# A change to a kernel

A Trainium2 kernel in raw Bass. Each change is traced through the code before it is run; then its result is given, and at the end why.

## The inputs

From the reference program:

~~~python
D_MODEL = 1024
BATCH = 1
SEQ = 512
DEPTH = 1
GRID_W = 64
CTX_LEN = 256
SSD_EXPAND = 2
D_INNER = SSD_EXPAND * D_MODEL
SSD_HEADDIM = 64
SSD_HEADS = D_INNER // SSD_HEADDIM
SSD_GROUPS = 4
SSD_STATE = 128
SSD_CONV = 5
SSD_CHUNK = 128
D_BC = SSD_GROUPS * SSD_STATE
D_XBC = D_INNER + 2 * D_BC
POOL_WINDOWS = (2, 4, 8, 16)
POOL_WIDTH = D_MODEL
POOL_GROUPS = len(POOL_WINDOWS)
POOL_GROUP_DIM = POOL_WIDTH // POOL_GROUPS
IN_SPLITS = (D_INNER, D_INNER + D_XBC, D_INNER + D_XBC + 2 * SSD_HEADS,
             D_INNER + D_XBC + 2 * SSD_HEADS + POOL_WIDTH)
IN_COLS = IN_SPLITS[-1] + 2 * D_MODEL
MOE_GROUPS = 4
MOE_EXPERTS_PER_GROUP = 8
MOE_EXPERTS = MOE_GROUPS * MOE_EXPERTS_PER_GROUP
MOE_TOP_K = 2
D_EXPERT = 512
MOE_BLOCK = 256
DEEPNORM_ALPHA = (2.0 * DEPTH) ** 0.25
DEEPNORM_BETA = (8.0 * DEPTH) ** -0.25
NORM_EPS = 1e-5
HEAD_DIM = 64
ATTN_HEADS = 8
ATTN_WIDTH = ATTN_HEADS * HEAD_DIM
ROPE_DIM = HEAD_DIM // 4
ROPE_THETA = 500000.0
HG_HEADS = 4
def setup_inputs(seed=0):
    out = dict(first_inputs(seed))
    for name, value in second_inputs(seed + 1).items():
        if name != "x":
            out[name + "_2"] = value
    return out
def setup_inputs(seed=0):
    import zlib
    import numpy as np
    out = dict(_drawn_inputs(seed))
    spreads = {}
    factors = {'ctx': 3.192,
     'conv_b': 4.468,
     'd_skip': 3.529,
     'b_router_group': 4.961,
     'b_router_expert': 6.749,
     'ffn1_norm_2': 5.463,
     'mix_norm_2': 3.493,
     'q_norm_2': 8.0,
     'k_norm_2': 8.0,
     'hg_out_norm_2': 7.486,
     'ffn2_norm_2': 7.761}
    for name, (base, spread) in spreads.items():
        noise = np.random.default_rng([zlib.crc32(name.encode()), seed]).standard_normal(out[name].shape)
        drawn = base * np.exp(spread * noise) if base else spread * noise
        out[name] = __import__('jax').numpy.asarray(drawn.astype(out[name].dtype))
    for name, factor in factors.items():
        out[name] = (out[name] * factor).astype(out[name].dtype)
    return out
~~~

## The kernel

This version passes the check below. Parts that the changes do not touch are left out, as marked.

~~~python
from contextlib import ExitStack
import numpy as np
import concourse.bass as bass
from concourse import mybir
F32 = mybir.dt.float32
FR = mybir.dt.float32r
I32 = mybir.dt.int32
U32 = mybir.dt.uint32
ALU = mybir.AluOpType
ACT = mybir.ActivationFunctionType
AX = mybir.AxisListType
ALPHA = 2.0 ** 0.25
# ... lines 13 to 20 left out
NHL = 5
# ... lines 22 to 38 left out
NPC = _n
PR_DTB, PR_ALOG, PR_SKIP, PR_RB = 0, 64, 128, 160
NPR = 196
# ... lines 42 to 64 left out
NKM = _n
# ... lines 66 to 93 left out
        self.of = {}
# ... lines 95 to 98 left out
        self.of[key] = i
# ... lines 100 to 120 left out
class Plan:
    def __init__(self, events):
        self.keys = [(key, kind) for what, key, kind in events if what == "take"]
        self.slot, self.before, self.half, self.half_before = [], [], [], []
        self.taken, self.done, self.lends, self.backs = {}, {}, [], []
        self.index = {key: n for n, (key, _kind) in enumerate(self.keys)}
        self.raw_free, self.half_free = [(i, None) for i in range(NRAW)], [(i, None) for i in range(NHL)]
# ... lines 128 to 184 left out
class ExpertTiles:
# ... lines 186 to 188 left out
        self.at, self.before, had = at, [], {}
# ... lines 190 to 238 left out
    def part(self, h):
        n, p = self.part_of[h]
        i = h % NHL
        return self.halves[:, i, 0, :], self.halves[:, i, 1, :], self.raw(n)[:, 1024 * p:1024 * p + 1024], n
    def hi(self, act, end):
        while self.hi_made < end:
# ... lines 245 to 247 left out
            if h >= NHL:
                act.wait_ge(*self.pe_out.when(("part", h - NHL)))
# ... lines 250 to 270 left out
        self.place, self.before, self.opened, self.numbers = {}, {}, {}, {}
# ... lines 272 to 311 left out
    def __init__(self, pe_out, dve_out, act_out, gathered, scattered, kept=None):
        self.kept = kept
        self.pe_out, self.dve_out, self.act_out = pe_out, dve_out, act_out
# ... lines 315 to 321 left out
        self.nc, self.I, self.source, self.slots, self.halves = nc, I, source, slots, halves
# ... lines 323 to 405 left out
            if self.plan.keys[n][1] == "quad":
                self.quads.ready(act, *self.plan.keys[n][0])
            else:
                act.wait_ge(*self.loads[self.plan.slot[n]].when(n))
            if self.plan.half_before[n] is not None:
                act.wait_ge(*self.pe_out.when(("used", self.plan.half_before[n])))
            self.nc.scalar.activation(hi, raw, ACT.Copy).then_inc(*self.w_hi.next(n))
    def lo(self, dve, *key, taken=False, itself=False):
        while self.lo_made < (self.upto(key) if itself else self.end(key, taken)):
            n = self.lo_made
            self.lo_made += 1
            if self.plan.keys[n][1] not in ("split", "quad"):
                continue
            hi, lo, raw = self.views(n)
            dve.wait_ge(*self.w_hi.when(n))
            self.nc.vector.tensor_tensor(lo, raw, hi.bitcast(F32), ALU.subtract).then_inc(*self.w_lo.next(n))
def build(nc, I, outT, counted):
    first = counted is None
    counted = counted or {}
    made = {}
    ctx = ExitStack()
    with ctx:
        def sem(name):
            return ctx.enter_context(nc.semaphore(name))
        def signal(name, step=1):
            made[name] = Signal(sem(name), counted.get(name, {}), step)
            return made[name]
        psum = Banks([ctx.enter_context(nc.psum_tensor(f"bank{i}", [128, 512], F32)) for i in range(8)],
                     counted.get("banks", {}))
        pe, dve, act, pool, sp = (Engine(e) for e in (nc.tensor, nc.vector, nc.scalar, nc.gpsimd, nc.sync))
        pe_out, dve_out, act_out, pool_out = (signal(n) for n in ("pe_out", "dve_out", "act_out", "pool_out"))
        w_hi, w_lo = signal("w_hi"), signal("w_lo")
        w_load = [signal(f"w_load{i}", 16) for i in range(NRAW)]
        w_early = [signal(f"w_early{i}", 16) for i in range(NMORE)]
        x_load = [signal(f"x_load{i}", 16) for i in range(8 + NPAIR)]
        x_hi, x_lo = signal("x_hi"), signal("x_lo")
        params_in, consts_in, x_again, ctx_in = (signal(n, 16) for n in ("params_in", "consts_in", "x_again", "ctx_in"))
        sel_in = signal("sel_in", 16)
        swap_in = [signal(f"swap_in{i}", 16) for i in range(2)]
        q_load = [signal(f"q_load{i}", 16) for i in range(6)]
        q_sum = [signal(f"q_sum{i}", 16) for i in range(6)]
        x_in = [signal(f"x_in{i}", 16) for i in range(2)]
        spilled = [signal(f"spilled{i}", 16) for i in range(2)]
        z_in = [signal(f"z_in{i}", 16) for i in range(2)]
        yz_out = [signal(f"yz_out{i}", 16) for i in range(2)]
        fetched = [signal(f"fetched{i}", 16) for i in range(4)]
        h2_out, tables_in, scattered, result_out = (signal(n, 16) for n in ("h2_out", "tables_in", "scattered", "result_out"))
        counts_in = signal("counts_in", 16)
        yz_in = [signal(f"yz_in{i}", 16) for i in range(6)]
        gathered = [signal(f"gathered{i}", 16) for i in range(2)]
        y_in = [signal(f"y_in{i}", 16) for i in range(4)]
        arena = ctx.enter_context(nc.sbuf_tensor("arena", [128, WORDS], F32))
        base = nc.sbuf_base - 4 * WORDS
        at = [0]
        def place(name, shape, dt=F32, off=None):
            w = 1
            for x in shape[1:]:
                w *= x
            o_ = at[0] if off is None else off
            w = (w + 7) // 8 * 8
            if off is None:
                at[0] += w
            assert o_ + w <= WORDS, (name, o_ + w)
            return nc.alloc_sbuf_tensor_at(name, shape, dt, offset=base + 4 * o_)
        cur = [0]
        def here(name, shape, dt=F32):
            w = 1
            for x in shape[1:]:
                w *= x
            t_ = place(name, shape, dt, off=cur[0])
            cur[0] += (w + 7) // 8 * 8
            return t_
        def phase(start):
            cur[0] = start
        ZD = nc.dram_tensor("z_scratch", (16, 128, 512), F32, kind="Internal").ap()
        GD = nc.dram_tensor("g_scratch", (16, 128, 512), F32, kind="Internal").ap()
        UD = nc.dram_tensor("u_scratch", (4, 128, 4, 256), F32, kind="Internal").ap()
        YZD = nc.dram_tensor("yz_scratch", (16, 128, 512), F32, kind="Internal").ap()
        H2 = nc.dram_tensor("h2_scratch", (512, 1024), F32, kind="Internal").ap()
        YD = nc.dram_tensor("y_scratch", (1024, 1024), F32, kind="Internal").ap()
# ... lines 486 to 498 stand in the diff
        gi = place("gi", [128, 4, 8], U32)
        vi = place("vi", [128, 4, 8], U32)
        eidi = place("eidi", [128, NOV + 1], I32)
        ix = place("ix", [128, 2, NBLK], U32)
        ixs = place("ixs", [128, 2, NBLK], U32)
        WROW, WROWS = (place("WROW" + p, [128, NBLK]) for p in ("", "S"))
        eids = place("eids", [128, 32], I32)
        SQ = place("SQ", [128, 512])
        RA = place("RA", [128, 512])
        TMP_AT = at[0]
        TMP = [place(f"tmp{i}", [128, 512]) for i in range(6)]
        DEC = at[0]
        dec = place("dec", [128, 6, 64])
        acs2 = place("acs2", [128, 4, 2, 64])
        acs = acs2[:, :, 0, :]
        src = place("src", [128, 4, 64])
        eacs = place("eacs", [128, 4, 64])
        tw = place("tw", [128, 4, 64])
        etot = place("etot", [128, 4, 64])
        cw = place("cw", [128, 2, 64])
        ats = place("ats", [128, 512], FR)
        oneh = place("oneh", [128, 64, 1], FR)
        DEC_END = at[0]
        W0 = at[0]
        XT = place("XT", [128, 8, 512])
        W1 = at[0]
        phase(W1)
# ... lines 526 to 535 stand in the diff
        Y = here("Y", [128, 4, 512])
        SQ3 = here("SQ3", [128, 512])
        XS = here("XS", [128, 4, 512])
        BT = here("BT", [128, 512])
        CTt = here("CTt", [128, 512])
        Bt = here("Bt", [128, 4, 128])
        CBT = here("CBT", [128, 512])
        XC = here("XC", [128, 2, 512])
        Bc = here("Bc", [128, 2, 128])
        ST = [here(f"ST{d}", [128, 512]) for d in range(2)]
        XCW = here("XCW", [128, 2, 512])
        CA.append(here("CA2", [128, 776]))
        dg = here("dg", [128, 8])
        coef = here("coef", [128, 4, 8])
        FB = [here(f"FB{i}", [128, 512]) for i in range(2)]
        SC = here("SC", [128, 8, 32])
        assert cur[0] <= W0 + 4096 + 8192
        E4 = [[TMP[0], TMP[1]], [TMP[2], TMP[3]]]
        SE = [TMP[2], TMP[3]]
        DG = TMP[2]
        MROW = XCW[:, 0, :]
        TQ = [TMP[4], TMP[5]]
# ... lines 558 to 564 stand in the diff
        UU = [[here(f"U{i}{p}", [128, 4, 256], FR) for p in "hl"] for i in range(2)]
        phase(AT)
        YPh = here("YPh", [128, 8, 512], FR)
        YPl = here("YPl", [128, 8, 512], FR)
        DD = [[here(f"D{i}{p}", [128, 2, 512], FR) for p in "hl"] for i in range(2)]
        EARLY_YZ, SPARE = 6, 3
        phase(AT + 8192)
        YZB = [here(f"YZB{i}", [128, 512]) for i in range(EARLY_YZ)]
        phase(AT + 8192)
        YHs = here("YHs", [128, SPARE, 512], FR)
        YLs = here("YLs", [128, SPARE, 512], FR)
        phase(AT + 8192)
        MGs = here("MGs", [128, 4, 2, 512], FR)
        phase(AT)
        MGt = here("MGt", [128, 4, 2, 512], FR)
        MG = [(MGs if k < 4 else MGt)[:, k % 4, :, :] for k in range(8)]
        phase(W1 + 2048)
        HR = here("HR", [128, 4, 1024])
# ... lines 583 to 593 stand in the diff
        pairs.append(here("pair3", [128, 2048]))
        assert cur[0] <= AT + 8192
        phase(AT + 8192)
        pairs = [here(f"pair{i}", [128, 2048]) for i in range(2)] + pairs
        XGs = place("XGs", [128, 4, 128], off=W1)[:, :, :]
        GTs_last = XG[0][:, 0:256].rearrange("p (k n) -> p k n", k=2)
        GTs = place("GTs", [128, 2, 128], off=EARLY_YI + 512)[:, :, :]
        ht_pairs = [place(f"ht_pair{i}", [128, 2048], off=HT_AT + 2048 * i) for i in range(4)]
        tmp_pair = place("tmp_pair", [128, 2048], off=TMP_AT + 1024)
# ... lines 603 to 610 stand in the diff
        TTl = here("TTl", [128, 3, 4, 256], FR)
        quad_slots = [here(f"quad{i}", [128, 1024])[:, :] for i in range(4)]
        quad_slots += [place(f"quad{i}", [128, 1024], off=DEC + 1024 * (i - 4))[:, :] for i in (4, 5)]
        BS = place("BS", [128, 8, 512], off=W1 + 2048)
        phase(W1)
# ... lines 616 to 622 stand in the diff
        AL = here("AL", [128, 1280])
        CS = here("CS", [128, 2, 512])
        PT = [here(f"PT{i}", [128, 4, 128]) for i in range(2)]
        MS = [here(f"ms{i}", [128, 8]) for i in range(3)]
        PB = [TMP[0], TMP[1], here("PB2", [128, 512])]
        AL_AT = [0, 128, 384, 768]
        SWAPPED = [TMP[5], PB[2]]
        phase(DEC)
        GG, EX, ATT, HGB = (here("hg" + n_, [128, 512])[:, :] for n_ in "abcd")
        RN = here("RN", [128, 512])
        assert cur[0] <= DEC_END
        phase(DEC)
        RC = here("RC", [128, 4, 512])
        assert cur[0] <= DEC_END
        phase(DEC)
        PICK = here("PICK", [128, 512], FR)
        YOh, YOl = (here("YO" + p, [128, 8, 128], FR) for p in "hl")
        assert cur[0] <= DEC_END
        phase(DEC)
        IDR = here("IDR", [128, 384], FR)
        SHIFT = [IDR[:, 128:384], IDR[:, 0:256]]
        ZZ = here("ZZ", [128, 8, 64])
        RR = here("RR", [128, 1024])
        MU_STD = here("MU_STD", [128, 512])
        assert cur[0] <= DEC_END
        QS = [EX, GG]
        QD, KD, KW, FF = TMP[2][:, :], TMP[3][:, :], TMP[4][:, :], TMP[5][:, :]
        KWT = RA[:, :].rearrange("p (t n) -> p t n", t=4)
        REC = SQ[:, :]
        SS = [CS[:, i // 4, (i % 4) * 128:(i % 4 + 1) * 128] for i in range(8)]
        phase(AT2)
        MXh = here("MXh", [128, 8, 512], FR)
        MXl = here("MXl", [128, 8, 512], FR)
        ro = [0]
        def rc(*shape):
            w = 1
            for x in shape:
                w *= x
            v = rt[:, ro[0]:ro[0] + w]
            ro[0] += w
            assert ro[0] <= 5500
            if len(shape) == 2:
                return v.rearrange("p (a b) -> p a b", a=shape[0])
            if len(shape) == 3:
                return v.rearrange("p (a b c) -> p a b c", a=shape[0], b=shape[1])
            return v
        lg, g8, gm, m32, lm, vm = rc(4, 36), rc(4, 8), rc(4, 8), rc(4, 32), rc(4, 32), rc(4, 8)
        OH, ohs, ga, ex, wt = rc(4, 2, 32), rc(4, 32), rc(4, 1), rc(4, 2), rc(4, 8)
        cnt, ove, send, sst, t32, eid, rk = rc(32), rc(32), rc(32), rc(32), rc(32), rc(NOV + 1), rc(4, 32)
        X, Y_, Q, R1, BL = rc(4, 2), rc(4, 2), rc(4, 2), rc(4, 2), rc(4, 2)
        PRD = rc(4, 2, 32)
        earlier = rc(5, 32)
        LE = rc(NOV, 32)
        SBA = rc(8, 128)
        SBB = rc(8, 2, NBLK)
        fl = rc(2, NBLK)
        em = rc(2, NBLK)
        SBW = rc(8, NBLK)
        GWB = rc(128)[0:36, :]
        bgv, slv, pbi, hi15, bgs, dia, tsl, esl = (rc(32) for _i in range(8))
        hn, scol, SL = rc(1), rc(1), rc(4, 2)
        RANK = rc(128)
        ixf = rc(2, NBLK)
        ROW0 = rc(4, 128)
        aa = TMP[5][:, 0:384].rearrange("p (t h) -> p t h", t=6)
        dtr, ab, e_, u_, l_ = (TMP[i][:, 0:384] for i in range(5))
        hgb = sm[:, 0:16].rearrange("p (k j) -> p k j", j=2)
        hg_, hb_ = hgb[:, :, 0], hgb[:, :, 1]
        ag_, ab_ = sm[:, 16:24], sm[:, 24:32]
        gw = sm[0:64, 72:74]
        lw = sm[:, 16:40]
        dc = sm[:, 40:48]
        gn_, bn_ = sm[:, 48:56], sm[:, 56:64]
        rtok = sm[:, 64:72]
        tok31 = sm[:, 74:75]
        mm, transpose = nc.tensor.matmul, nc.tensor.transpose
        activation = nc.scalar.activation
        tensor_tensor, tensor_scalar = nc.vector.tensor_tensor, nc.vector.tensor_scalar
        scalar_tensor_tensor = nc.vector.scalar_tensor_tensor
        def K(name, w=128, p=128):
            return km[0:p, KM[name]:KM[name] + w]
        def C(name, i, w=1):
            return pc[:, PC[name] + i:PC[name] + i + w]
# ... lines 706 to 714 left out
        ring = Weights(nc, I, lambda k: resolve(I, k),
                       [raw[:, i, :] for i in range(NRAW)] + [early[:, i, :] for i in range(NMORE)], HLB,
# ... lines 717 to 729 left out
        def keep_busy(bank, n):
            for _i in range(n):
                ins = mm(bank[:, :], K("ident"), km[:, 0:512], start=True, stop=True)
# ... lines 733 to 768 left out
        def pe_start():
# ... lines 770 to 782 left out
            pe.wait_ge(*consts_in.when("pr"))
# ... lines 784 to 868 left out
        def pe_scan(gap):
# ... lines 870 to 880 left out
            pe.wait_ge(*consts_in.when("pr"))
            pe.wait_ge(*act_out.when("dtc"))
            for i in range(6):
                ins = transpose(bank[:, i * 64:(i + 1) * 64], CA[0][0:64, cols(i)], K("ident", 64, 64))
# ... lines 885 to 909 left out
            def place_chunk(kind, xc):
                ca = CA[PLACE[xc]]
# ... lines 912 to 916 left out
            for g in range(4):
# ... lines 918 to 957 left out
                for step in range(4):
                    cs_ = (step, 3 - step)
                    for d in range(2):
                        bank = psum.take(pe, ("off", g, step, d))
# ... lines 962 to 965 left out
                        mm(bank[:, :], CTt[:, cols(cs_[d])], ST[d][:, :], start=True, stop=True).then_inc(
                            *pe_out.next(("off", g, step, d)))
# ... lines 968 to 978 left out
                    for d in range(2):
                        psum.give(("off", g, step, d), dve_out, ("tq", g, step, d))
# ... lines 981 to 1210 left out
        def first_ranks(p):
            return km[:, KM["ident"] + 64 * (p % 2):KM["ident"] + 64 * (p % 2) + 32]
# ... lines 1213 to 1227 left out
        def pe_experts(tiles, psum, S, blocks):
# ... lines 1229 to 1255 left out
            def small_gate_up(j):
                pe.wait_ge(*S.act_out.when(("xg", j, 0)))
                bank = psum.take(pe, ("gu", j))
                for a in range(2):
                    n0, gate = tiles.whole(pe, j, "eg", a, 4)
                    n1, up = tiles.whole(pe, j, "eu", a, 4)
                    for kk in range(4):
                        k = 4 * a + kk
                        x = XGs[:, k % 4, 64 * (k // 4):64 * (k // 4) + 64]
# ... lines 1265 to 1752 left out
        def act_start():
            s = KM["sel"]
            nc.scalar.dma_start(km[:, s:NKM], I["km"][:, s:NKM]).then_inc(*sel_in.next("sel"))
            act.wait_ge(*params_in.when("pc"))
# ... lines 1757 to 1770 left out
            nc.scalar.dma_start(km[:, 0:s], I["km"][:, 0:s]).then_inc(*consts_in.next("km"))
            nc.scalar.dma_start(pr[:, :], I["pr"]).then_inc(*consts_in.next("pr"))
# ... lines 1773 to 1784 left out
        def act_scan(gap):
            ring.hi(act, "wdt", 0)
            act.wait_ge(*pe_out.when("dt"))
            activation(CA[0][0:64, 0:512], psum["dt"][0:64, :], ACT.Copy).then_inc(*act_out.next("dt"))
            act.wait_ge(*pe_out.when("dtc"))
            activation(CA[0][0:64, 512:768], psum["dtc"][0:64, 0:256], ACT.Copy).then_inc(*act_out.next("dtc"))
# ... lines 1791 to 1800 left out
            activation(sm[:, 0:64], pr[:, PR_ALOG:PR_ALOG + 64], ACT.Exp).then_inc(*act_out.next("alog"))
# ... lines 1802 to 1811 left out
            act.wait_ge(*consts_in.when("pr"))
            activation(ats[:, :], psum["ats"][:, :], ACT.Copy).then_inc(*act_out.next("ats"))
            for i in range(2):
                p = slice(64 * i, 64 * i + 64)
                activation(oneh[p, :, 0], km[p, KM["ident"] + 64 * i:KM["ident"] + 64 * i + 64], ACT.Copy).then_inc(
# ... lines 1817 to 1831 left out
            for g in range(4):
                made = []
                for kind, xc in ORDER[g]:
# ... lines 1835 to 1840 left out
                    activation(CB[i][:, 2:514], psum[("conv", xc)][:, :], ACT.Copy).then_inc(*act_out.next(("in", xc)))
                    n = 512
                    if kind != "c":
                        n = 770
                        act.wait_ge(*pe_out.when(("convc", xc)))
                        activation(CB[i][:, 516:772], psum[("convc", xc)][:, 0:256], ACT.Copy).then_inc(
# ... lines 1847 to 1850 left out
                    ca = CA[PLACE[xc]][:, 0:n]
# ... lines 1852 to 2024 left out
        def act_experts(tiles, psum, S, blocks):
            def turn_in(j):
                if j:
                    act.wait_ge(*S.pe_out.when(("eu", j - 1, 3)))
                if tiles.small[j]:
                    act.wait_ge(*S.pe_out.when(("xg", j, 0)))
                    activation(XGs, psum[("xg", j, 0)][:, :].rearrange("p (k n) -> p k n", k=4), ACT.Copy).then_inc(
                        *S.act_out.next(("xg", j, 0)))
                    return
                for q in range(2):
                    if S.kept and j == 0 and q == 1:
                        tiles.hi(act, NHL)
# ... lines 2037 to 2381 left out
        def dve_modulation(blocks):
            dve.wait_ge(*pe_out.when(("turned", blocks[-1])))
            for b in blocks:
                tensor_tensor(mod[:, 4 * b:4 * b + 4, :],
                              psum[("turned", blocks[0])][:, 8 * b:8 * b + 8].rearrange("p (c j) -> p c j", j=2),
                              bc(pc[:, PC["b_ada"] + 4 * b:PC["b_ada"] + 4 * b + 4], 2), ALU.add).then_inc(
# ... lines 2388 to 2393 left out
        def dve_modulation_later():
            for b in range(4, 12):
                for a in range(4):
                    yield
                    if a == 3:
                        dve.wait_ge(*pe_out.when(("turned", b)))
                        tensor_tensor(mod[:, 4 * b:4 * b + 4, :],
                                      psum[("turned", b)][:, 0:8].rearrange("p (c j) -> p c j", j=2),
                                      bc(pc[:, PC["b_ada"] + 4 * b:PC["b_ada"] + 4 * b + 4], 2), ALU.add).then_inc(
# ... lines 2403 to 2429 left out
        def dve_start():
            nc.vector.memset(SC[:, :, :], 0.0).then_inc(*dve_out.next("sc0"))
            dve.wait_ge(*params_in.when("pc"))
# ... lines 2433 to 2454 left out
            for i in range(2):
                nc.vector.memset(CB[i][:, :], 0.0).then_inc(*dve_out.next("pad"))
# ... lines 2457 to 2478 left out
        def dve_scan(gap):
# ... lines 2480 to 2484 left out
            dve.wait_ge(*consts_in.when("pr"))
            tensor_tensor(dtr.rearrange("p (t h) -> p t h", t=6), psum["dtT"][:, 0:384].rearrange("p (t h) -> p t h", t=6),
                          pr[:, PR_DTB:PR_DTB + 64].unsqueeze(1).to_broadcast([128, 6, 64]), ALU.add).then_inc(
# ... lines 2488 to 2549 left out
            for g in range(4):
                made = []
                for kind, xc in ORDER[g]:
                    ring.lo(dve, "wxbc", xc, taken=True)
                    m = chunks.index((kind, xc))
                    ca, cb = CA[PLACE[xc]], CB[m % 2]
# ... lines 2556 to 2602 left out
                tensor_tensor(coef[:, :, :], coef[:, :, :],
                              pr[:, PR_SKIP + 8 * g:PR_SKIP + 8 * g + 8].unsqueeze(1).to_broadcast([128, 4, 8]),
# ... lines 2605 to 2612 left out
                for step in range(4):
                    cs_ = (step, 3 - step)
                    if step < 3:
# ... lines 2616 to 2620 left out
                        for d in range(2):
                            dve.wait_ge(*pe_out.when(("off", g, step, d)))
# ... lines 2623 to 2632 left out
                    for d in range(2):
                        dve.wait_ge(*pe_out.when(("off", g, step, d)))
                        if step:
                            dve.wait_ge(*pool_out.when(("y", g, step - 1, d)))
                        tensor_tensor(r8(TQ[d][:, :]), r8(psum[("off", g, step, d)][:, :]),
# ... lines 2638 to 2641 left out
                for h in range(8):
# ... lines 2643 to 2649 left out
                    if g == 3 and h in (3, 5, 7):
                        dve.wait_ge(*pe_out.when(("off", 3, 3, 1)))
# ... lines 2652 to 2802 left out
        def dve_router():
# ... lines 2804 to 2821 left out
            tensor_tensor(lg, psum["lgT"][:, 0:144].rearrange("p (t n) -> p t n", t=4),
                          pr[:, PR_RB:PR_RB + 36].unsqueeze(1).to_broadcast([128, 4, 36]), ALU.add).then_inc(
# ... lines 2824 to 2878 left out
            for b in range(2, OVB + 1):
# ... lines 2880 to 2884 left out
                else:
                    tensor_tensor(esl, km[:, KM["iota"] + 1:KM["iota"] + 33], pbi, ALU.subtract).then_inc(*dve_out.next())
# ... lines 2887 to 3473 left out
        def pool_scan():
            pool.wait_ge(*dve_out.when("sq0"))
            gating = iter(())
            for g in range(4):
                made = None
                for kind, xc in ORDER[g] + [(None, None)]:
                    next(gating, None)
                    if made and made[0] != "x":
# ... lines 3482 to 3484 left out
                        nc.gpsimd.tensor_copy(BT[:, :] if made[0] == "b" else CTt[:, :],
                                              CA[PLACE[made[1]]][:, 0:512]).then_inc(*pool_out.next((made[0] + "t", g)))
# ... lines 3487 to 3689 left out
        nc.sync.dma_start(pc[:, :], I["pc"]).then_inc(*params_in.next("pc"))
# ... lines 3691 to 3714 left out
        tiles = ExpertTiles(nc, [j > 1 and j % 2 == 0 for j in range(32)], weights,
                            raw_pairs + [p[:, :] for p in pairs + ht_pairs + [tmp_pair, dec_pair]],
                            [0, 1, *others_at, *15 * [0, 1, 4, 5, *others_at], 2, 3],
                            HLB, x_load, x_hi, x_lo, pe_out, kept=True)
# ... lines 3719 to 3747 left out
        S = Signals(pe_out, dve_out, act_out, gathered, scattered, kept=31)
# ... lines 3749 to 3757 left out
        engines = (pe, dve, act, pool, sp)
# ... lines 3759 to 3762 left out
        with nc.If(nov > 0):
# ... lines 3764 to 3776 left out
            tiles2 = ExpertTiles(nc, [False] * NOV, theirs, raw_pairs, 3 * NOV * [0, 1], HLB, o_load, o_hi, o_lo, o_pe)
# ... lines 3778 to 3841 left out
        table.update(tiles=ring.events, banks=psum.of, o_banks=psum2.of)
        assert first or table == counted, [n for n in table if table[n] != counted[n]]
# ... lines 3844 to 3863 left out
def _constants():
# ... lines 3865 to 3867 left out
    km = np.zeros((128, NKM), f)
    def put(name, a):
        a = np.asarray(a, f)
        km[:, KM[name]:KM[name] + a.shape[1]] = a
# ... lines 3872 to 3881 left out
    km[:, KM["mF"]:KM["mF"] + 128] = (n >= m).astype(np.uint32).view(f)
# ... lines 3883 to 3895 left out
    km[:, KM["hgm"]:KM["hgm"] + 128] = np.where((m // 64 == n // 64) & (m <= n), 1, 0).astype(np.uint32).view(f)
# ... lines 3897 to 3925 left out
    return {"km": km, "cs": cs, "al": c(al), "rst": c(rst), "pm": c(pm), "rc": rc}
def _lay_out(x):
# ... lines 3928 to 3930 left out
    pc = [_cols(a["b_ada"][0]), _cols(a["b_gate"][0]),
# ... lines 3932 to 3937 left out
    pr = np.concatenate([a["dt_bias"].reshape(-1), a["a_log"].reshape(-1), a["d_skip"].reshape(-1),
# ... lines 3939 to 3942 left out
    r = {
        "pc": np.ascontiguousarray(np.concatenate(pc, axis=1)),
        "pr": np.ascontiguousarray(np.broadcast_to(pr[None], (128, NPR))),
# ... lines 3946 to 3972 left out
~~~

## The check

Each version is built for the chip and then run in the instruction-level simulator with its race detector on. The run must end, and the outputs must be finite and agree with the reference within bounds. A version can fail by a data race, a semaphore race, a deadlock, NaN or inf, wrong values, a read of memory that it has not written, or a refusal by the build. The simulator fills memory that was never written with NaN and refuses most reads of bytes that still belong to an earlier tile.

## Change 1, to the kernel above

~~~diff
--- before.py
+++ after.py
@@ -486,13 +486,13 @@
         H2_BY_HALF = H2.rearrange("(i p) (h n) -> p i h n", p=128, h=2)
         H2_HALVES, YD_HALVES = (t.rearrange("r (h n) -> (r h) n", h=2) for t in (H2, YD))
         raw = place("raw", [128, NRAW, 1024])
+        HLB = place("HLB", [128, NHL, 2, 1024], FR)
+        km = place("km", [128, NKM])
+        pc = place("pc", [128, NPC])
+        pr = place("pr", [128, NPR])
         HT_AT = at[0]
         HTh = place("HTh", [128, 8, 512], FR)
         HTl = place("HTl", [128, 8, 512], FR)
-        km = place("km", [128, NKM])
-        pr = place("pr", [128, NPR])
-        HLB = place("HLB", [128, NHL, 2, 1024], FR)
-        pc = place("pc", [128, NPC])
         mod = place("mod", [128, 48, 2])
         sm = place("sm", [128, 80])
         wk = place("wk", [128, 4, 2])
@@ -526,10 +526,11 @@
         CTX = here("CTX", [128, 8, 256])
         early = here("early", [128, NMORE, 1024])
         phase(W0 + 4096 + 8192)
+        CB = [here(f"CB{i}", [128, 776]) for i in range(2)]
+        CA = [here(f"CA{i}", [128, 776]) for i in range(2)]
         HCh = here("HCh", [128, 8, 256], FR)
         HCl = here("HCl", [128, 8, 256], FR)
-        CB = [here(f"CB{i}", [128, 776]) for i in range(2)]
-        CA = [here(f"CA{i}", [128, 776]) for i in range(2)]
+        phase(cur[0] + 16)
         YZT = [here(f"YZT{i}", [128, 512]) for i in range(2)]
         SQ2 = here("SQ2", [128, 512])
         phase(W0)
@@ -558,7 +559,8 @@
         ZB = [SQ2, RA]
         phase(W1)
         ACC = here("ACC", [128, 8, 512])
-        AT = cur[0]
+        AT = cur[0] + 48
+        phase(AT)
         YL_ = here("YL_", [128, 8, 512], FR)
         YH = here("YH", [128, 8, 512], FR)
         phase(W0)
@@ -583,11 +585,12 @@
         rt = here("rt", [128, 5500])
         LGT = here("LGT", [36, 512])
         assert cur[0] <= AT + 8192
-        phase(W1)
+        phase(W1 + 16)
         XGh, XGl = (here("XG" + p, [128, 8, 128], FR) for p in "hl")
         XG = [here(f"XG{i}", [128, 1024]) for i in range(2)]
         YO = [here(f"YO{i}", [128, 1024]) for i in range(2)]
         pairs = [here("pair2", [128, 2048])]
+        phase(cur[0] + 16)
         EARLY_YI = cur[0]
         GT = here("GT", [128, 512])
         GTh, GTl = (here("GT" + p, [128, 4, 128], FR) for p in "hl")
@@ -603,8 +606,8 @@
         dec_pair = place("dec_pair", [128, 2048], off=DEC)
         phase(W1)
         YI = here("YI", [128, 4, 2, 1024])
-        assert cur[0] == EARLY_YI
-        phase(W1)
+        assert cur[0] <= EARLY_YI
+        phase(W1 + 32)
         FA = here("FA", [128, 6, 2, 512], FR)
         FAh, FAl = FA[:, :, 0, :], FA[:, :, 1, :]
         TTh = here("TTh", [128, 3, 4, 256], FR)
@@ -616,7 +619,8 @@
         HV = here("HV", [128, 4, 512])
         MX = here("MX", [128, 8, 512])
         RST = here("RST", [128, 512])
-        AT2 = cur[0]
+        AT2 = cur[0] + 48
+        phase(AT2)
         QT = here("QT", [128, 4, 512])
         KT = here("KT", [128, 4, 512])
         VV = here("VV", [128, 4, 512])
~~~

### Trace

1. The diff, hunk by hunk.
   - Hunk 1: `HLB`, `km`, `pc`, `pr` move ahead of `HT_AT`; `HTh` and `HTl` follow.
   - Hunk 2: `CB` and `CA` go before `HCh`/`HCl`, and `YZT`, `SQ2` move up 16 words.
   - Hunk 3: `AT` gains 48 words, with a `phase(AT)`.
   - Hunk 4: the expert buffers start at `W1 + 16`, and 16 more words precede `EARLY_YI`.
   - Hunk 5: the `YI` assert becomes `<=`; `FA` starts at `W1 + 32`.
   - Hunk 6: `AT2` gains 48 words, with a `phase(AT2)`.
   - No instruction, semaphore, PSUM bank or shape changes.

2. Hunk 1. `place` rounds every size up to 8 words, so a permutation keeps the sum and `mod` starts where it did. `ht_pairs` use `off=HT_AT + 2048 * i`, i = 0..3, which is 8192 words. `HTh` and `HTl` take 4096 each and directly follow `HT_AT`, so these views still cover exactly those two. The other addresses taken from `at[0]` (`TMP_AT`, `DEC`, `W0`, `W1`) do not move. This closes.

3. Hunk 2, relative to `W0` (`W1` = 4096). The start is 12288.
   - Old: `HCh` 12288..14336, `HCl` ..16384, `CB` ..17936, `CA` ..19488, `YZT` 19488.
   - New: `CB` 12288..13840, `CA` ..15392, `HCh` ..17440, `HCl` ..19488, `YZT` 19504..20528, `SQ2` ..21040.
   Does the scan layout from `W0` reach `CB`? Sum: Y 2048, SQ3 2560, XS 4608, BT/CTt/Bt/CBT 6656, XC 7680, Bc 7936, ST 8960, XCW 9984, CA2 10760, dg and coef 10800, FB 11824, SC 12080. That is below 12288. `CB` is cleared in `dve_start` by `memset(CB[i][:, :], 0.0)` under its own name, so the pads are written.

4. Hunk 3. `AT` = 8192 + 48 = 8240. `YL_` is 8240..12336 and `YH` is 12336..16432. Previously `YH` lay exactly on `HCh`/`HCl`; now it lies on `CB`, `CA` and part of `HCh`, and `YL_` reaches 48 words into `CB[0]`. Can `YH` be written while the convolution still uses `CB`/`CA`? The writers of `YH` are left out.
   `YL_` already lay on scan buffers (`XCW`, `CA2`, `FB`, part of `ST`). The six `YZB` loads formerly lay on `CB`/`CA`, 16384..19456, and so must have followed their last reads. If `YH` is made from reloaded `YZB` data, it follows too. That source is not printed, so the question remains partly open.

5. `YZB` is now 16432..19504, and `YZT` starts at 19504, so they touch without overlap. That accounts for the 16 added words. `YZB` now covers most of `HCh` and all of `HCl`, whose last readers are the context convolution inputs. ScalarE copies `psum[("convc", xc)]` after `pe_out.when(("convc", xc))` into `CB`, and the chunk in `CA` is made from it. A guard on the last `CA` read therefore comes after those matmuls.

6. Other `AT` users. `YPh`/`YPl` end at 16432 and `DD` at 20528, starting where they did relative to `AT`. `HR` is at 6144..10240, `rt` takes 5504 to 15744, and `LGT` ends at 16256, against a bound of 16432.

7. Hunk 4, relative to `W1`. `XGh` 16, `XGl` 1040..2064, `XG` 2064..4112, `YO` 4112..6160, `pair2` 6160..8208, `EARLY_YI` 8224, `GT`s to 9760, `pair3` to 11808, bound 12336. `pair0` and `pair1` take 12336..16432. All are disjoint.
   `XGs` stays at 0..512, while `XGh` chunks 0..3 are 16..528. A small tile still touches only the first half of `XGh`, and `turn_in` waits `S.pe_out.when(("eu", j - 1, 3))` before either write. `GTs` at `EARLY_YI + 512` still falls on `GTh`.

8. `YI` is 0..8192 with 2048 words per token tile. Tile 1 now meets 16 words of `XGl`, tile 2 meets `XG[1]`, and tile 3 meets `YO[1]`. Can a fetch of tile 3 pass a scatter from `YO[1]`? The fetched rows are expert outputs at indirect positions in `YD`, which makes sense only after all scatters. The Trainium skill says a full DMA completion count means the data has landed, so the sources are then free. The exact wait is left out. `YI` ends 32 words below `EARLY_YI`, so `GT` is safe and the loosened assert holds.

9. Hunk 5. `FA` is 32..6176, `TTh` to 9248, `TTl` to 12320, four quads to 16416. `BS` stays at 2048..6144. Previously `FA` slots 0 and 1 ended exactly at 2048, clear of `BS`. Now slot 1 is 1056..2080 and shares 32 words with `BS[0]`. Slot 5 likewise ends at 6176 and meets `RST`, 6144..6656. If a bank is drained into `BS[0]` while TensorE still reads slot 1, that is a race. The code writing `BS` and releasing `FA` slots is left out, so no failure can be followed from the printed lines.

10. Hunk 6. `AT2` = 6704. QT, KT, VV end at 12848, AL 14128, CS 15152, PT 16176, MS 16200, PB2 16712. Quad 0 (12320..13344) meets VV and AL, quad 1 AL and CS, quad 2 CS and PT, quad 3 PT, MS and PB2, the same sets as before. `MXh`/`MXl` move with `AT2`.

11. Space. The highest end is `SQ2` at `W0` + 21040, formerly 21024, a growth of 64 bytes per partition. `WORDS`, `NKM`, `NPC` and `NRAW` are left out, so the total cannot be formed. `place` asserts on an overflow, and the printed asserts hold.

12. Weighing. The offsets meet exactly where it matters (`YZB` against `YZT`, `YI` against `EARLY_YI`), and relative overlaps are mostly preserved. The riskiest new accesses are `BS[0]` over 32 words of `FA` slot 1, which no printed line closes, and `YH` over `CB`/`CA`, closed only if its data comes through `YZB`. With no failure followed to its end, a pass is the likelier forecast; a data race is the main alternative.

Verdict before the run: it passes the check (chance of passing: 62 in 100).

### Result

The version failed with a data race.

~~~text
RaceCondition: Single-core race (core 0)
WRITE(XGl_141) without proper synchronization with prior op READ(HR_137) that updates h2_out to 16, but this WRITE only waited on h2_out >= 0. The prior op is SDMA packets on HWDGE queue of Activation (qActDynamicHW) engines 0,1,2,3,4,5,6,7,8,9,10,11,12,13,14,15 (#86 on engine 0).
Prior Instruction I-8428 : ACT DMACopy wait:S[act_out]>=391 out=[dt.float32@h2_scratch_set:[[1024, 128], [131072, 4], [1, 512]]] in=[dt.float32@HR_137_set:[[4096, 128], [1024, 4], [1, 512]]] queue=qActDynamicHW mode=Copy oob_is_err=True cce_op=AluOpType.bypass single_packet=False ant_dge_precooked=True  update:S[h2_out]+=16
Current Instruction I-8590 : DVE TensorTensor wait:S[act_out]>=398 out=[dt.float32r@XGl_141_set+512:[[1024, 128], [1, 512]]] in=[dt.float32@bank1_set:[[512, 128], [1, 512]], dt.float32@XGh_140_set+512:[[1024, 128], [1, 512]]] op=AluOpType.subtract  update:S[dve_out]++1
~~~

## Trying a fix

The DVE subtraction I-8590 writes `XGl` columns 512 to 1023 while the Activation DMA I-8428 still reads `HR` for `h2_out`; its wait is on `act_out`. Relative to `W1`, `phase(W1 + 16)` puts `XGl` at 1040..2064, while `HR` starts at 2048: 16 shared words. Formerly they touched. Step 7 compared only the expert buffers. The repair must separate them; starting at `W1` also lifts `YO[1]` off `rt`, without moving `HR`.

The same slip: `phase(W1 + 32)` makes `FA` slot 1 enter `BS[0]` (step 9) and slot 5 enter `RST`; start it at `W1`. `pair0` moved to 12336..14384 with `AT`, so quad 2 enters it. Starting the quads at `AT + 8192` restores their match with the pairs and with `VV`, `AL`, `CS`.

~~~diff
--- before.py
+++ after.py
@@ -586,5 +586,5 @@
         LGT = here("LGT", [36, 512])
         assert cur[0] <= AT + 8192
-        phase(W1 + 16)
+        phase(W1)
         XGh, XGl = (here("XG" + p, [128, 8, 128], FR) for p in "hl")
         XG = [here(f"XG{i}", [128, 1024]) for i in range(2)]
@@ -608,9 +608,10 @@
         YI = here("YI", [128, 4, 2, 1024])
         assert cur[0] <= EARLY_YI
-        phase(W1 + 32)
+        phase(W1)
         FA = here("FA", [128, 6, 2, 512], FR)
         FAh, FAl = FA[:, :, 0, :], FA[:, :, 1, :]
         TTh = here("TTh", [128, 3, 4, 256], FR)
         TTl = here("TTl", [128, 3, 4, 256], FR)
+        phase(AT + 8192)
         quad_slots = [here(f"quad{i}", [128, 1024])[:, :] for i in range(4)]
         quad_slots += [place(f"quad{i}", [128, 1024], off=DEC + 1024 * (i - 4))[:, :] for i in (4, 5)]
~~~

`XGl` ends at 2048 where `HR` begins, so the reported bytes are no longer shared. `YI` ends at 8192 below `EARLY_YI` at 8208, and `pair3` ends at 11792. `FA` again meets `BS` only in slots 2 to 5. Quad 3 ends at 16432, where `SQ2` starts, so space does not grow. The 16-word shift of `GT` over `rt`, and the 48-word shift of `QT` over `TTh`, could still expose a guard in left-out lines. A pass is likely. Chance of passing: 82 in 100.

The patched version passed the check.

The run confirms that moving `XGl` off `HR` clears the reported race; it was a simulator run, not one on a chip. This cures the fault by separating the bytes and adds no wait. The try says that the repair must separate them, but a wait for the full `h2_out` count before the writes to the shared words could also have ordered them. It gives up two shifts of the change, `W1 + 16` and `W1 + 32`. Whether the overlaps of `FA`, of the quads, and of `YO[1]` with `rt` were races rests on left-out lines, and no run tested the `FA` and quad edits alone.

## Why change 1 failed

A DVE write and an Activation DMA's read of SBUF buffers that share no bytes need no order. Before the change `XGl` was 1024..2048 from `W1` and ended where `HR` began, and that exact meeting protected the passing kernel. Once bytes are shared, the write must come after the copy's reads, and the message says that it only waited on `h2_out >= 0`. The Trainium skill's DMA page makes the full completion increment the sign of a finished transfer. On a chip the DMA could otherwise copy `XGl` data into `H2` (not run), depending on timing.

The trace in hindsight. Steps 6 and 7 both held the deciding numbers and never compared them. Step 6 gave "`HR` is at 6144..10240" from `W0`, which is 2048..6144 from `W1`. Step 7 gave "`XGl` 1040..2064" from `W1` and closed with "All are disjoint", which is true only among the expert buffers themselves. Step 6 checked only the upper bound of the `HR`, `rt`, `LGT` group.

Step 9 did this comparison for `FA` slot 1 and `BS` and found a 32-word overlap of the same kind. The patched version removes it, but the first run stopped at another pair, so it shows nothing of whether that overlap was a race.

Step 10 compared the quads with the attention buffers and not with the pairs. At 14368, quad 2 began 16 words inside `pair0`, which step 7's base of 12336 carries to 14384.

Step 12 says that `YI` meets `EARLY_YI` exactly. That contradicts step 8: `YI` ended at 8192 and `EARLY_YI` was 8224, a gap of 32 words. Step 12 also named `BS` and `YH` as the riskiest new accesses, while the reported race was in a pair that it did not list.

Step 5 says that `YZB` covers most of `HCh`. By the trace's own numbers `YZB` starts at 16432 and `HCh` is 15392..17440, so it covers 1008 of 2048 words, just under half. This slip has no part in the failure.

To carry over. When a group of overlaid SBUF buffers is shifted, compare each new range, at both ends, with every buffer of the other phases that shares the region, above all where two met exactly. An engine's write that newly overlaps the source of an outgoing DMA must be ordered after that DMA's reads, for example by a wait, direct or through another engine, for its full completion count.
